# A change to a kernel

A Trainium2 kernel in raw Bass. Each change is traced through the code before it is run; then its result is given, and at the end why.

## The inputs

From the reference program:

~~~python
D_MODEL = 1024
BATCH = 1
SEQ = 256
DEPTH = 1
GRID_W = 64
MEM_LEN = 256
MEM_HEADS = 4
MEM_HEAD_DIM = 128
HEAD_DIM = 64
NA_HEADS = 8
NA_WIN_ROWS = 8
NA_WIN_COLS = 16
DIL_GROUPS = ((128, 1), (512, 4), (2048, 16))
DIL_HEADS_PER_GROUP = 4
DIL_HEADS = DIL_HEADS_PER_GROUP * len(DIL_GROUPS)
DIL_BLOCK = 128
T5_BUCKETS = 32
T5_MAX_DIST = 1024
N_EXPERTS = 32
TOP_K = 4
D_FF = D_MODEL
SWIGLU_ALPHA = 1.702
SWIGLU_LIMIT = 7.0
MOE_BLOCK = 128
RMS_EPS = 1e-6
NEG_INF = -1e30
N_BRANCH = 3
WIDTH_A = NA_HEADS * HEAD_DIM
WIDTH_B = DIL_HEADS * HEAD_DIM
WIDTH_B_OUT = DIL_HEADS_PER_GROUP * HEAD_DIM
WIDTH_C = MEM_HEADS * MEM_HEAD_DIM
IN_COLS = 3 * WIDTH_A + 3 * WIDTH_B + WIDTH_C + N_BRANCH * D_MODEL
kernel_name = "hybrid_gated_na_dilated_mem_moe_encoder"
_drawn_inputs = setup_inputs
def setup_inputs(seed: int = 0) -> dict:
    key = jax.random.key(seed)
    ks = jax.random.split(key, 24)
    f32 = jnp.float32
    nrm = lambda k, shape, s: jax.random.normal(k, shape, f32) * s
    L = DEPTH
    return {
        "x": nrm(ks[0], (BATCH, SEQ, D_MODEL), 1.0),
        "mem": nrm(ks[1], (BATCH, MEM_LEN, D_MODEL), 1.0),
        "attn_norm_g": 1.0 + nrm(ks[2], (L, D_MODEL), 0.02),
        "mem_norm_g": 1.0 + nrm(ks[3], (L, D_MODEL), 0.02),
        "w_in": nrm(ks[4], (L, D_MODEL, IN_COLS), D_MODEL ** -0.5),
        "w_mem_kv": nrm(ks[5], (L, D_MODEL, 2 * WIDTH_C), D_MODEL ** -0.5),
        "na_rpb": nrm(ks[6], (L, NA_HEADS, 2 * NA_WIN_ROWS - 1, 2 * NA_WIN_COLS - 1), 0.2),
        "t5_rel_bias": nrm(ks[7], (T5_BUCKETS, DIL_HEADS), 0.2),
        "w_branch_a": nrm(ks[8], (L, WIDTH_A, D_MODEL), WIDTH_A ** -0.5),
        "w_branch_b": nrm(ks[9], (L, WIDTH_B_OUT, D_MODEL), WIDTH_B_OUT ** -0.5),
        "w_branch_c": nrm(ks[10], (L, WIDTH_C, D_MODEL), WIDTH_C ** -0.5),
        "w_out": nrm(ks[11], (L, D_MODEL, D_MODEL), D_MODEL ** -0.5),
        "ffn_norm_g": 1.0 + nrm(ks[12], (L, D_MODEL), 0.02),
        "router_w": nrm(ks[13], (L, D_MODEL, N_EXPERTS), D_MODEL ** -0.5),
        "router_b": nrm(ks[14], (L, N_EXPERTS), 0.01),
        "expert_w_gate_up": nrm(ks[15], (L, N_EXPERTS, D_MODEL, 2 * D_FF), D_MODEL ** -0.5),
        "expert_b_gate_up": nrm(ks[16], (L, N_EXPERTS, 2 * D_FF), 0.02),
        "expert_w_down": nrm(ks[17], (L, N_EXPERTS, D_FF, D_MODEL), D_FF ** -0.5),
        "expert_b_down": nrm(ks[18], (L, N_EXPERTS, D_MODEL), 0.02),
        "final_norm_g": 1.0 + nrm(ks[19], (D_MODEL,), 0.02),
    }
def setup_inputs(seed=0):
    import zlib
    import numpy as np
    out = dict(_drawn_inputs(seed))
    spreads = {}
    factors = {'mem_norm_g': 5.021,
     'expert_b_gate_up': 5.124,
     'expert_b_down': 5.932,
     'final_norm_g': 8.055,
     'na_rpb': 2.867,
     't5_rel_bias': 6.426,
     'router_b': 3.416}
    for name, (base, spread) in spreads.items():
        noise = np.random.default_rng([zlib.crc32(name.encode()), seed]).standard_normal(out[name].shape)
        drawn = base * np.exp(spread * noise) if base else spread * noise
        out[name] = __import__('jax').numpy.asarray(drawn.astype(out[name].dtype))
    for name, factor in factors.items():
        out[name] = (out[name] * factor).astype(out[name].dtype)
    return out
~~~

## The kernel

This version passes the check below. Parts that the changes do not touch are left out, as marked.

~~~python
import math
from contextlib import ExitStack
import numpy as np
import concourse.bass as bass
from concourse import mybir
F32 = mybir.dt.float32
F32R = mybir.dt.float32r
I32 = mybir.dt.int32
ALU = mybir.AluOpType
ACT = mybir.ActivationFunctionType
AX_X = mybir.AxisListType.X
P = 128
D = 1024
KC = D // P
S = 256
T = S // P
MEM = 256
GRID_W, WIN_COLS, WIN_ROWS = 64, 16, 8
# ... lines 19 to 25 left out
EXPERTS, TOP_K = 32, 4
# ... lines 27 to 31 left out
BLK = 64
CHUNK = 2048
RING = 20
ARENA = 47600
# ... lines 36 to 42 stand in the diff
REL = 2 * S
IMG = 2 * P + 2
SLOTS_W = 256
FRONT = ([("mem", i) for i in range(4)] + [("in", i) for i in (15, 16)] + [("in", i) for i in range(15)]
         + [("in", i) for i in range(17, 21)]
         + [("branch_a", 0), ("in", 25), ("in", 26), ("branch_a", 1), ("in", 27), ("branch_c", 0), ("in", 28),
            ("branch_c", 1), ("in", 21), ("branch_b", 0), ("in", 22), ("in", 23), ("in", 24)]
# ... lines 50 to 55 stand in the diff
WIDE_LAST = [i + 1 for i in WIDE_FIRST]
# ... lines 57 to 62 stand in the diff
LAST_OF_B = (8, 11)
# ... lines 64 to 69 left out
STEP_SLOT = {s: i for i, s in STEP_AFTER.items()}
# ... lines 71 to 77 stand in the diff
QK_DONE, QKV_DONE = {"C": 6, "A": 10, "B": 18}, {"C": 6, "A": 12, "B": 21}
QKT = {0: 8, 1: 10, 2: 12, 3: 14, 6: 16, 7: 18, 8: 20, 9: 22, 10: 0, 11: 2, 15: 4, 16: 6}
# ... lines 80 to 85 left out
    kind, _, g = UNITS[u]
    return kind == "B" and g > 0
def image_rows(u):
    kind, j, g = UNITS[u]
    return 2 * j if kind == "A" else NA_HEADS + g * GROUP_HEADS + 2 * j
def unit_blocks(u):
    kind, j, g = UNITS[u]
# ... lines 93 to 96 left out
PART_PAIRS = ((0, 0), (1, 0), (0, 1))
def output_blocks(o):
    kind, j, _ = UNITS[last_unit_of(o)]
# ... lines 100 to 103 left out
    return gate_up_chunk(n + 1) + KC if n + 1 < EXPERTS else EXPERT_CHUNKS * EXPERTS - 4
# ... lines 105 to 111 stand in the diff
        order += [(n, *t) for t in (lent if n == LENT_TO else long if FIRST_LONG <= n < EXPERTS - 1 else short)]
        order += [(n - 1, *t) for t in (first_down if n == 1 else down if n < EXPERTS - 1 else end_down)]
# ... lines 114 to 122 left out
def build(nc, t):
    w_in = t["w_in"].rearrange("l (k p) c -> (l p) k c", p=P)
    w_mem = t["w_mem_kv"].rearrange("l (k p) c -> (l p) k c", p=P)
    w_out = t["w_out"].rearrange("l (k p) c -> (l p) k c", p=P)
# ... lines 127 to 132 left out
    with ExitStack() as ctx:
        def sb(name, shape, dt=F32):
            return ctx.enter_context(nc.sbuf_tensor(name, shape, dt))
        def sem(name):
            return ctx.enter_context(nc.semaphore(name))
        ident = sb("ident", [P, P])
        g_rows = sb("g_rows", [4 * KC, P])
        g_cols = sb("g_cols", [P, 4 * KC])
        eps = sb("eps", [P, 1])
        x = sb("x_tokens", [P, T, D])
        xn = sb("x_normed", [P, T, D])
        hHL = sb("h_T_parts", [P, 2, KC, S], F32R)
        h_at = nc.sbuf_base - 2 * KC * S * 4
        until_ranked = sb("until_ranked", [P, 512])
        rw = until_ranked[:, 0:KC * EXPERTS].rearrange("p (k e) -> p k e", k=KC)
# ... lines 148 to 156 left out
        MOE0 = RING * CHUNK
        arena = nc.alloc_sbuf_tensor_at("arena", [P, ARENA], F32, offset=base)
        ring = arena[:, 0:RING * CHUNK].rearrange("p (r c) -> p r c", r=RING)
        def split_at(name, at, *dims):
            return nc.alloc_sbuf_tensor_at(name, [P, *dims], F32R, offset=base + 4 * at)
        def area(off, *dims):
            n = int(np.prod(dims))
            assert off + n <= ARENA
            flat = arena[:, off:off + n]
            if len(dims) == 2:
                return flat.rearrange("p (a b) -> p a b", a=dims[0])
            if len(dims) == 3:
                return flat.rearrange("p (a b c) -> p a b c", a=dims[0], b=dims[1])
            if len(dims) == 4:
                return flat.rearrange("p (a b c d) -> p a b c d", a=dims[0], b=dims[1], c=dims[2])
            return flat
# ... lines 173 to 175 left out
        v_at, qk_at = stats_at + 256, QK_SLOT * CHUNK
# ... lines 177 to 189 left out
        mem_n = area(GATE_SLOT * CHUNK, T, D)
        t5_rows = area(GATE_SLOT * CHUNK, REL)[0:DIL_HEADS, :]
# ... lines 192 to 208 stand in the diff
            half = v[:, :, 0:512] if lo >= 512 else mv
            return half[:, :, lo % 512:lo % 512 + width]
# ... lines 211 to 213 left out
        place = [MOE0]
        def moe(*dims):
# ... lines 216 to 228 stand in the diff
        wT_sel = moe(S)[0:EXPERTS, :]
        pick = split_at("pick", place[0], 2, 2 * BLK)
# ... lines 231 to 235 left out
        tmp_a, tmp_b, count = moe(T, EXPERTS), moe(T, EXPERTS), moe(EXPERTS)
        w_sel, keys = moe(T, EXPERTS), moe(T, EXPERTS + 4)
# ... lines 238 to 243 stand in the diff
        final = xn[:]
        ps = ctx.enter_context(nc.psum_tensor("ps", [P, 8, 512], F32))
        landed = [sem(f"landed{i}") for i in range(RING)]
        lent_in = {c: sem(f"lent_in{c}") for c in LENT}
        sums_open, overflow_added = sem("sums_open"), sem("overflow_added")
        first_in, t5_in_done, consts_in = sem("first_in"), sem("t5_in_done"), sem("consts_in")
# ... lines 250 to 257 left out
        chunk_used = sem("chunk_used")
        gcols_ps, gcols_ok = sem("gcols_ps"), sem("gcols_ok")
        t5_ps, t5_copied = sem("t5_ps"), sem("t5_copied")
        rstd_ready, x1T_act, x1T_dve, parts_ps, parts_in, square_parts = (
            sem("rstd_ready"), sem("x1T_act"), sem("x1T_dve"), sem("parts_ps"), sem("parts_in"), sem("square_parts"))
        x1_turned = sem("x1_turned")
        high_ready, low_ready = sem("high_ready"), sem("low_ready")
        normed, tile_normed = sem("normed"), sem("tile_normed")
        ones_ready, first_half_in = sem("ones_ready"), sem("first_half_in")
        turned = sem("turned")
        h_high, h_low = sem("h_high"), sem("h_low")
        sums_ready = sem("sums_ready")
# ... lines 270 to 275 stand in the diff
        pv_done, out_high, out_low = sem("pv_done"), sem("out_high"), sem("out_low")
# ... lines 277 to 288 left out
        dve_chain = sem("dve_chain")
# ... lines 290 to 300 stand in the diff
                       LENT[0]: [bias_flat[:, 0:512], bias_flat[:, 512:1024], until_ranked[:], until_routed],
# ... lines 302 to 313 left out
        def bcast(ap, axis, n):
            dims = [list(d) for d in ap.ap]
            return bass.AP(ap.tensor, ap.offset, dims[:axis] + [[0, n]] + dims[axis:])
# ... lines 317 to 329 left out
        def _(sp):
            def load_weights(e, j, m, r):
# ... lines 332 to 336 left out
                sp.dma_start(ring[:, r:r + m, :].rearrange("p r c -> p (r c)"), src).then_inc(landed[r], 16)
            def lend(c, first, n, place):
                e, j, _ = TRANSFERS[c]
                src = w_gu[bass.ds(e, 1), :, j * CHUNK + 512 * first:j * CHUNK + 512 * (first + n)].rearrange("o p c -> (o p) c")
                sp.dma_start(place, src).then_inc(lent_in[c], 16)
            for tt in range(T):
                sp.dma_start(mem_raw[:, tt, :], t["mem"].rearrange("b (t p) d -> (b p) t d", p=P)[:, tt, :]).then_inc(mem_in[tt], 16)
            sp.dma_start(ident[:], t["ident"]).then_inc(first_in, 16)
            sp.dma_start(g_rows[:], t["g_rows"]).then_inc(first_in, 16)
            for i in range(NF):
                if i == 1:
                    sp.dma_start(x[:], t["x"].rearrange("b (p t) d -> (b p) t d", p=P)).then_inc(x_in, 16)
# ... lines 349 to 355 stand in the diff
                if i in WIDE_FIRST or i in WIDE_LAST:
                    late = int(i in WIDE_LAST)
# ... lines 358 to 365 stand in the diff
                else:
                    src, dst = w_br[kind][:, :, n * 512:(n + 1) * 512], dst.rearrange("p (k c) -> p k c", k=4)
# ... lines 368 to 374 stand in the diff
                    if c == MEM_V_SLOT:
                        sp.wait_ge(branch_evac, 4)
                    if c == QK_SLOT:
                        sp.wait_ge(chunk_used, ONLY_B + 1)
# ... lines 379 to 381 left out
                if i == FRONT_RING - 1:
                    sp.dma_start(na_mask[:], t["na_mask"]).then_inc(consts_in, 16)
                    sp.dma_start(earlier, t["earlier"]).then_inc(consts_in, 16)
                    sp.dma_start(stack4[:], t["stack4"]).then_inc(consts_in, 16)
# ... lines 386 to 401 left out
            def load_bias():
                for part in range(2):
                    for h in range(2):
                        row = EXPERTS * (2 * part + h)
                        sp.dma_start(bias_raw[row:row + EXPERTS], b_gu[0].rearrange("e (b h c) -> h e b c", b=2, h=2)[h]
                                     ).then_inc(bias_in, 16)
# ... lines 408 to 416 stand in the diff
# ... lines 417 to 421 left out
            for c, (_, _, m) in TRANSFERS.items():
                if c < RING or c in LENT:
                    continue
                sp.wait_ge(chunk_used, NF + c - RING + m)
# ... lines 426 to 435 left out
            with sp.If(0 < n_over):
                sp.dma_start(far_iota, bass.AP(t["iota"].tensor, 0, [[0, P], [1, D]])).then_inc(iota_in, 16)
                with sp.Fori(0, MAX_OVERFLOW) as b:
                    with sp.If(b < n_over):
                        e_b = sp.value_load(ovf[0:1, bass.ds(b, 1)], min_val=0, max_val=EXPERTS - 1)
                        sp.wait_ge(chunk_used, b * EXPERT_CHUNKS + (NF + ALL_CHUNKS))
# ... lines 442 to 448 left out
        def _(pool):
            for i in range(NF):
                if i:
# ... lines 452 to 462 stand in the diff
            def mm(out, lhsT, rhs, start, stop, **kw):
                return nc.tensor.matmul(out, lhsT, rhs, start=start, stop=stop, **kw)
            def turn(src, m, first_bank):
                pe.wait_ge(normed, m + 1)
                for k in range(KC):
                    for tt in range(T):
                        last = nc.tensor.transpose(ps[:, first_bank + k // 2, (k % 2) * S + tt * P:(k % 2) * S + (tt + 1) * P],
                                                   src[:, tt, k * P:(k + 1) * P], ident[:])
                    if k % 2:
                        last.then_inc(turned, 1)
            pe.wait_ge(ones_ready, 1)
# ... lines 474 to 481 stand in the diff
                if u:
                    pe.wait_ge(scores_drained, u)
                else:
                    pe.wait_ge(h_low, 8)
# ... lines 486 to 516 left out
            def attend(u):
# ... lines 518 to 541 left out
                if kind == "C":
                    for hh in range(2):
                        for kt in range(T):
                            h = 2 * j + hh
# ... lines 546 to 562 stand in the diff
                    pe.wait_ge(high_ready, 2 * i + 1 + k // (kc // 2))
                if a == 2 and k == 0:
                    pe.wait_ge(low_ready, i + 1)
            def turn_merged(q):
                pe.wait_ge(merged_ready, q + 1)
                for k in range(2):
                    for tt in range(T):
# ... lines 570 to 607 stand in the diff
                w = [part.rearrange("p (k c) -> p k c", k=4) for part in (high_of(i), low_of(i))]
                bank = PLAIN[i - late] % 2
                for tt in range(T):
                    if not late and tt == 1 and i:
                        pe.wait_ge(front_evac, PLAIN[i])
                    for a, (ha, wa) in enumerate(PART_PAIRS):
                        for k in range(4):
                            if tt == 0:
                                parts_of_chunk(i, a, k, 4)
                            last = mm(ps[:, (bank + tt) % 2, :], h[:, ha, 4 * late + k, tt * P:(tt + 1) * P], w[wa][:, k, :],
                                      not late and a == 0 and k == 0, late == 1 and a == 2 and k == 3)
                    if late and tt == 0:
# ... lines 620 to 629 stand in the diff
                    pe.wait_ge(t5_in_done, 48)
                    mm(ps[0:DIL_HEADS, 7, :], t5_in[:], onehot[:], True, True).then_inc(t5_ps, 1)
                if kind.startswith("branch"):
                    pe.wait_ge(scores_drained, NU)
                    if i - PLAIN[i]:
                        pe.wait_ge(branch_evac, i - PLAIN[i])
                    pe.wait_ge(out_low, {"branch_a": 6, "branch_c": 2, "branch_b": 8}[kind])
                    outs = {"branch_a": (2, 3, 4, 5), "branch_c": (0, 1), "branch_b": (6, 7)}[kind]
                    high = [b + a for b, n_blocks in map(output_blocks, outs) for a in range(n_blocks)]
# ... lines 639 to 651 left out
                    last.then_inc(chunk_used, 1)
                elif i in WIDE_FIRST or i in WIDE_LAST:
                    if i in WIDE_FIRST:
# ... lines 655 to 669 stand in the diff
# ... lines 670 to 672 left out
                    if 0 <= s - PV_LAG < NU:
# ... lines 674 to 684 stand in the diff
                cols = slice(256 * half, 256 * half + 256)
                mm(ps[:, 7, cols], ident[:], x[:, 1, 512 + 256 * half:768 + 256 * half], half == 0, False, skip_group_check=True)
            open_half_with_x(0)
            pe.wait_ge(parts_in, 1)
# ... lines 689 to 857 left out
        def _(act):
# ... lines 859 to 867 left out
# ... lines 868 to 880 stand in the diff
                    act.wait_ge(chunk_used, i - 1)
                for h in range(2):
                    half = slice(h * CHUNK // 2, (h + 1) * CHUNK // 2)
                    nc.scalar.copy(high_of(i)[:, half], raw_of(i)[:, half]).then_inc(high_ready, 1)
            act.wait_ge(eps_ready, 1)
# ... lines 886 to 892 stand in the diff
            high_part(1)
            def exps(u):
# ... lines 895 to 897 left out
                for hh in range(2):
                    for tt in range(T):
                        p = scores[:, u % 4, hh, tt, 0:P if own_parity(u) else S]
                        last = nc.scalar.activation(p, p, ACT.Exp, bias=neg_max[:, o, 2 * hh + tt:2 * hh + tt + 1],
                                                    accum_out=exp_sum[:, u, 2 * hh + tt:2 * hh + tt + 1])
# ... lines 903 to 911 left out
            def move_wide(i, tt):
# ... lines 913 to 922 left out
                e.then_inc(front_evac, 1)
            for i, (kind, n) in enumerate(FRONT):
                if i == 1:
                    high_of_turned(hHL, 1, 1, range(4, 8))
                if i in WIDE_LAST:
                    act.wait_ge(wide_done, WIDE_LAST.index(i) + 1)
                    move_wide(i, 0)
# ... lines 930 to 936 stand in the diff
                if i in WIDE_LAST:
                    act.wait_ge(chunk_used, i + 1)
                    move_wide(i, 1)
                elif kind in ("mem", "in") and i not in WIDE_FIRST:
                    act.wait_ge(chunk_used, i + 1)
# ... lines 942 to 961 left out
# ... lines 962 to 971 stand in the diff
                    u = s - TURN_LAG
                    if 0 <= u < NU:
# ... lines 974 to 977 left out
                        nc.scalar.copy(pT[:, u % 2, 1, 0:k], ps[:, 7, 0:k * S].rearrange("p (k q) -> p k q", k=k)).then_inc(pT_act, 1)
# ... lines 979 to 983 left out
                    if 0 <= u < NU and u == last_unit_of(OUTPUT_OF[u]):
                        o = OUTPUT_OF[u]
# ... lines 986 to 1008 stand in the diff
# ... lines 1009 to 1011 left out
            nc.scalar.copy(bias_parts[:], bias_raw[:]).then_inc(bias_high, 1)
# ... lines 1013 to 1065 left out
        def _(dve):
# ... lines 1067 to 1078 left out
            def low_of_turned(parts, turn_no, gain, banks, first=0):
                for q, bank in enumerate(banks, first):
# ... lines 1081 to 1094 stand in the diff
                    return vec.tensor_tensor(m, g, y, ALU.mult)
                link(vec.tensor_tensor(g, g, y, ALU.mult))
                return vec.tensor_tensor(m, m, g, ALU.add)
            vec.memset(eps[:], EPS).then_inc(eps_ready, 1)
# ... lines 1099 to 1105 stand in the diff
                else:
                    dve.wait_ge(first_half_in, 16)
# ... lines 1108 to 1114 stand in the diff
            vec.tensor_copy(t5_rows, ps[0:DIL_HEADS, 7, :]).then_inc(t5_copied, 1)
            for i, (kind, n) in enumerate(FRONT):
                if kind in ("branch_a", "branch_c"):
                    dve.wait_ge(chunk_used, i + 1)
                    dve.wait_ge(front_evac, PLAIN[i])
                    merge(ps[:, 2:4, :], int(kind != "branch_c"), 512 * n, 512, kind == "branch_c").then_inc(branch_evac, 1)
                if ONLY_B <= i < OUT0:
                    q = i - ONLY_B
                    dve.wait_ge(chunk_used, ONLY_B + 1)
                    dve.wait_ge(front_evac, PLAIN[i + 1])
                    b = 2 + 2 * (q // 2)
# ... lines 1126 to 1146 stand in the diff
                    s = STEP_AFTER[i]
                    if s < NU:
# ... lines 1149 to 1155 left out
                        for tt in range(T):
                            src = ps[:, 2:4, tt * S:(tt + 1) * S]
                            dst = src if kind_u == "A" else scores[:, s % 4, :, tt, :]
# ... lines 1159 to 1204 left out
                    if 0 <= u < NU and u == last_unit_of(OUTPUT_OF[u]):
                        dve.wait_ge(out_high, OUTPUT_OF[u] + 1)
                        high, low, src = output_parts(OUTPUT_OF[u])
                        vec.tensor_tensor(low, src, high.bitcast(F32), ALU.subtract).then_inc(out_low, 1)
            link(vec.memset(logits[:, :, EXPERTS:], SENTINEL))
            link(vec.memset(keys[:, :, EXPERTS:], -NO_SLOT))
            vec.memset(b_tmp[:], 0.0).then_inc(gu_drained, 1)
# ... lines 1212 to 1218 stand in the diff
                link(vec.scalar_tensor_tensor(logits[:, tt, 0:EXPERTS], ps[:, 0, 128 + tt * EXPERTS:128 + (tt + 1) * EXPERTS],
                                              rstd[:, 2, tt:tt + 1], rb[:], ALU.mult, ALU.add))
            for tt in range(T):
                link(vec.max(top8[:, tt, :], logits[:, tt, :]))
            vec.tensor_scalar(neg_top, top8[:, :, 0], -1.0, None, ALU.mult).then_inc(top_ready, 1)
# ... lines 1224 to 1332 left out
    half = T5_BUCKETS // 2
# ... lines 1334 to 1348 left out
    col = np.arange(GRID_W)
# ... lines 1350 to 1383 left out
~~~

## The check

Each version is built for the chip and then run in the instruction-level simulator with its race detector on. The run must end, and the outputs must be finite and agree with the reference within bounds. A version can fail by a data race, a semaphore race, a deadlock, NaN or inf, wrong values, a read of memory that it has not written, or a refusal by the build. The simulator fills memory that was never written with NaN and refuses most reads of bytes that still belong to an earlier tile. The race detector takes semaphore waits and drains, with what follows from them, as order. Queue order serves between TensorE's matmuls and transposes, except in the row-tile case below; on another engine it does not order a compute instruction's write after an earlier compute instruction's read, whatever the distance. It also counts as data races, when nothing orders them, two engines on one PSUM bank and 32-partition quadrant, reads included; two matmuls from different row tiles of one tiling mode into one bank and quadrant; and two Pool instructions in which different Q7 cores both read or both write the same 16 partitions, the cores being counted from each operand's start partition. A wait on an engine's compute instruction covers its earlier compute instructions. Most reads of SBUF or PSUM bytes last written under another tensor's name are refused, padding included.

## Change 1, to the kernel above

~~~diff
--- before.py
+++ after.py
@@ -36,7 +36,7 @@
 MEM_V_SLOT, SCORE_SLOT, GATE_SLOT, QK_SLOT = 7, 8, 10, 17
 FRONT_SLOT, FRONT_RING = 12, 4
 HIGH_SLOTS = (11, 16)
-LATE_HIGHS = {40: 0, 41: 1}
+LATE = {40: 1, 41: 0}
 IMAGES = 3
 EXPERT_CHUNKS = 12
 MAX_OVERFLOW = S * TOP_K // BLK
@@ -50,6 +50,7 @@
          + [("out", i) for i in range(4)])
 NF = len(FRONT)
 OUT0 = NF - 4
+assert tuple(LATE) == (NF - 2, NF - 1)
 LAST_A, ONLY_B = FRONT.index(("branch_a", 1)), FRONT.index(("branch_b", 0))
 WIDE = (("mem", 2), ("in", 4), ("in", 12), ("in", 17), ("in", 19), ("in", 25))
 WIDE_FIRST = [i for i, chunk in enumerate(FRONT) if chunk in WIDE]
@@ -57,6 +58,7 @@
 assert all(FRONT[i + 1] == (FRONT[i][0], FRONT[i][1] + 1) for i in WIDE_FIRST)
 PLAIN = [sum(not kind.startswith("branch") for kind, _ in FRONT[:i]) for i in range(NF + 1)]
 MERGE_BANK = (6, 7, 2, 3)
+OUT_BANK = ((PLAIN[OUT0] % 2, (PLAIN[OUT0] + 1) % 2), (6, 7))
 UNITS = [("C", 0, 0), ("C", 1, 0)] + [("A", j, 0) for j in range(4)] + [("B", j, g) for j in range(2) for g in range(3)]
 NU = len(UNITS)
 OUTPUT_OF = [0, 1, 2, 3, 4, 5, 6, 6, 6, 7, 7, 7]
@@ -71,7 +73,7 @@
 DOWN_BIAS_AT = {10: (0, 0), 11: (0, 1), 12: (1, 0), 13: (1, 1)}
 IMAGE_AFTER = {u: 9 if u < 2 + IMAGES else STEP_SLOT[u - IMAGES] + FRONT_RING for u in range(2, NU)}
 EARLY_AFTER = {8: (0,), 12: (2,), 16: (4,), 20: (6,), 34: (8,), 36: (7,), 38: (17,)}
-FIRST_LAP = {10: 39, 14: 40, 16: 40, 12: NF, 18: NF}
+FIRST_LAP = {12: 38, 10: 39, 14: 40, 16: 40, 18: 40, 19: NF}
 FIRST_LONG = 4
 LENT_TO = 6
 LENT = tuple(EXPERT_CHUNKS * LENT_TO + j for j in (1, 2, 3))
@@ -105,7 +107,7 @@
 def transfers():
     short, long, down = [(j, 2) for j in range(0, KC, 2)], [(0, 4), (4, 4)], [(KC, 2), (KC + 2, 2)]
     end_down = [(KC, 2), (KC + 2, 1), (KC + 3, 1)]
-    first_down = [(KC, 1), (KC + 1, 1), (KC + 2, 2)]
+    first_down = [(KC + j, 1) for j in range(4)]
     order = [(0, 0, 2), (0, 2, 2), (0, 4, 2), (0, 6, 1), (0, 7, 1)]
     for n in range(1, EXPERTS):
         lent = [(0, 4), (4, 1), (5, 1), (6, 1), (7, 1)]
@@ -192,17 +194,21 @@
         scores = ring[:, SCORE_SLOT:SCORE_SLOT + 2, :].rearrange("p a (b h t k) -> p (a b) h t k", b=2, h=2, t=2)
         qkP = split_at("attention_parts", qk_at, 24, S)
         mkP = split_at("memory_parts", MEM_V_SLOT * CHUNK + T * MEM_HEADS * MEM_HD, MEM_HEADS, MEM)
-        mergedHL = split_at("merged_T_parts", qk_at + 8 * S, 2, KC, S)
+        mergedHL = split_at("merged_T_parts", qk_at + 8 * S, 2, 2, KC // 2, S)
         mHL = split_at("mem_T_parts", qk_at + 8 * S, 2, KC, MEM)
         w_high = [split_at("w_high", HIGH_SLOTS[0] * CHUNK, CHUNK), split_at("w_high_odd", HIGH_SLOTS[1] * CHUNK, CHUNK)]
         w_low = [split_at(f"w_low{'abcd'[r]}", (FRONT_SLOT + r) * CHUNK, CHUNK) for r in range(FRONT_RING)]
         late_high = nc.alloc_sbuf_tensor_at("late_high", [P, 2, CHUNK], F32R, offset=h_at)
+        late_raw = area(MOE0, 2, CHUNK)
+        late_low = split_at("late_low", MOE0, 2, CHUNK)
         def raw_of(i):
+            if i in LATE:
+                return late_raw[:, LATE[i], :]
             return ring[:, FRONT_SLOT + i % FRONT_RING, :]
         def high_of(i):
-            return late_high[:, LATE_HIGHS[i], :] if i in LATE_HIGHS else w_high[i % 2][:]
+            return late_high[:, LATE[i], :] if i in LATE else w_high[i % 2][:]
         def low_of(i):
-            return w_low[i % FRONT_RING][:]
+            return late_low[:, LATE[i], :] if i in LATE else w_low[i % FRONT_RING][:]
         def gate_cols(buf, lo, width):
             if buf:
                 return gates[:, :, lo:lo + width]
@@ -216,13 +222,11 @@
             at = place[0]
             place[0] += int(np.prod(dims))
             return area(at, *dims)
-        x1T = area(MOE0, KC, S)
-        sq_tmp = xn[:, :, 0:SLOTS_W]
+        x1T = xn[:].rearrange("p t c -> p (t c)").rearrange("p (k s) -> p k s", k=KC)
         P_pair, PW = moe(T, 2 * BLK), moe(T, 2 * BLK)
         WT = moe(2, S)
         ends_le = area(place[0], MAX_OVERFLOW, EXPERTS)
         gate_c, up_c = moe(512), moe(512)
-        iota, part_sums = moe(BLK), moe(T, 4)
         router_parts = area(place[0], S)
         sig = moe(512)
         y_sb, aT = gate_c, moe(4, P)
@@ -238,6 +242,8 @@
         okeys = moe(T, EXPERTS)
         extra, ends = moe(EXPERTS), moe(EXPERTS)
         ovf_f = moe(MAX_OVERFLOW)
+        assert place[0] >= MOE0 + 2 * CHUNK
+        iota, part_sums = moe(BLK), moe(T, 2)
         behind_work = area(ARENA - CHUNK, CHUNK)
         assert place[0] <= ARENA - CHUNK
         final_g, far_iota, b_dn = x[:, 0, :], x[:, 1, :], x[0:EXPERTS, 1, :]
@@ -270,6 +276,8 @@
         sq_done, std_ready = sem("sq_done"), sem("std_ready")
         probs_exp = sem("probs_exp")
         front_evac, wide_done = sem("front_evac"), sem("wide_done")
+        late_in = {i: sem(f"late_in{i}") for i in LATE}
+        rw_scaled = sem("rw_scaled")
         scores_ready, scores_drained = sem("scores_ready"), sem("scores_drained")
         max_ready, exp_done, inverse_ready, divided = sem("max_ready"), sem("exp_done"), sem("inverse_ready"), sem("divided")
         probs_turned, pT_dve, pT_act = sem("probs_turned"), sem("pT_dve"), sem("pT_act")
@@ -290,11 +298,14 @@
         eps_ready = sem("eps_ready")
         block = ctx.enter_context(nc.Block())
         def front_landed(eng, i):
-            eng.wait_ge(landed[FRONT_SLOT + i % FRONT_RING], 16 * (i // FRONT_RING + 1))
+            if i in LATE:
+                eng.wait_ge(late_in[i], 16)
+            else:
+                eng.wait_ge(landed[FRONT_SLOT + i % FRONT_RING], 16 * (i // FRONT_RING + 1))
         def ring_slot(c):
             return c % RING
         def front_fills(r):
-            return len(range(r - FRONT_SLOT, NF, FRONT_RING)) if FRONT_SLOT <= r < FRONT_SLOT + FRONT_RING else 0
+            return len(range(r - FRONT_SLOT, NF - len(LATE), FRONT_RING)) if FRONT_SLOT <= r < FRONT_SLOT + FRONT_RING else 0
         x_flat = x[:].rearrange("p t c -> p (t c)")
         bias_flat = bias_raw[:].rearrange("p b c -> p (b c)")
         lent_pieces = {LENT[2]: [behind_work[:, 512 * i:512 * (i + 1)] for i in range(4)],
@@ -349,7 +360,7 @@
                     sp.dma_start(t5_in[0:T5_BUCKETS, :], t["t5_rel_bias"]).then_inc(t5_in_done, 16)
                     sp.dma_start(t5_in[T5_BUCKETS:T5_BUCKETS + 3, :], t["group_of_head"]).then_inc(t5_in_done, 16)
                     sp.dma_start(onehot[:], t["bucket_onehot"]).then_inc(t5_in_done, 16)
-                if i >= FRONT_RING:
+                if FRONT_RING <= i and i not in LATE:
                     sp.wait_ge(chunk_used, i - FRONT_RING + 1)
                 kind, n = FRONT[i]
                 dst = raw_of(i)
@@ -358,8 +369,11 @@
                     first = (n - late) * SLOTS_W
                     src = {"mem": w_mem, "in": w_in}[kind][:, 4 * late:4 * late + 4, first:first + 2 * SLOTS_W]
                     dst = dst.rearrange("p (k c) -> p k c", k=4)
-                elif kind in ("mem", "in", "out"):
-                    src = {"mem": w_mem, "in": w_in, "out": w_out}[kind][:, :, n * SLOTS_W:(n + 1) * SLOTS_W]
+                elif kind == "out":
+                    src = w_out[:, 4 * (n // 2):4 * (n // 2) + 4, 512 * (n % 2):512 * (n % 2) + 512]
+                    dst = dst.rearrange("p (k c) -> p k c", k=4)
+                elif kind in ("mem", "in"):
+                    src = {"mem": w_mem, "in": w_in}[kind][:, :, n * SLOTS_W:(n + 1) * SLOTS_W]
                     dst = dst.rearrange("p (k c) -> p k c", k=KC)
                 elif kind == "branch_b":
                     src, dst = w_br[kind], dst.rearrange("p (k c) -> p k c", k=2)
@@ -368,7 +382,7 @@
                 if i == 0:
                     sp.dma_start(dst[:, 0:KC // 2], src[:, 0:KC // 2]).then_inc(first_half_in, 16)
                     dst, src = dst[:, KC // 2:], src[:, KC // 2:]
-                sp.dma_start(dst, src).then_inc(landed[FRONT_SLOT + i % FRONT_RING], 16)
+                sp.dma_start(dst, src).then_inc(late_in[i] if i in LATE else landed[FRONT_SLOT + i % FRONT_RING], 16)
                 for c in EARLY_AFTER.get(i, ()):
                     if c == SCORE_SLOT:
                         sp.wait_ge(pv_done, NU)
@@ -408,9 +422,10 @@
             sp.wait_ge(merged_ready, 4)
             sp.dma_start(iota, bass.AP(t["iota"].tensor, 0, [[0, P], [1, BLK]])).then_inc(iota_in, 16)
             for c, used in FIRST_LAP.items():
+                if used == NF:
+                    sp.wait_ge(chunk_used, NF - 1)
+                    load_bias()
                 sp.wait_ge(chunk_used, used)
-                if c == 12:
-                    load_bias()
                 load_weights(*TRANSFERS[c], ring_slot(c))
             sp.wait_ge(normed, 3)
             sp.wait_ge(tile_normed, 1)
@@ -452,11 +467,12 @@
                     front_landed(pool, i)
                 for h in range(2):
                     half = slice(h * CHUNK // 2, (h + 1) * CHUNK // 2)
-                    pool.wait_ge(high_ready, 2 * i + h + 1)
+                    pool.wait_ge(high_ready, 2 * i + h + 1 if i else 2)
                     last = nc.gpsimd.tensor_tensor(low_of(i)[:, half], raw_of(i)[:, half],
                                                    high_of(i)[:, half].bitcast(F32), ALU.subtract)
                 last.then_inc(low_ready, 1)
             pool.wait_ge(rstd_ready, 1)
+            pool.wait_ge(parts_ps, 1)
             nc.gpsimd.tensor_scalar(by_row(xn, 0), rows_of(x, 0), rstd[:, 2, 0:1], None, ALU.mult).then_inc(normed, 1)
         @block.tensor
         def _(pe):
@@ -474,8 +490,8 @@
             for _ in range(WARM):
                 mm(ps[:, 5, 0:P], ones, ones, True, True)
             pe.wait_ge(first_in, 32)
-            nc.tensor.transpose(ps[:, 6, 0:4 * KC], g_rows[:], ident[0:4 * KC, 0:4 * KC]).then_inc(gcols_ps, 1)
-            turn(mem_n, 0, 0)
+            nc.tensor.transpose(ps[:, 3, 0:4 * KC], g_rows[:], ident[0:4 * KC, 0:4 * KC]).then_inc(gcols_ps, 1)
+            turn(mem_n, 0, 4)
             def head_scores(u):
                 kind, j, g = UNITS[u]
                 pe.wait_ge(front_evac, QK_DONE[kind])
@@ -546,17 +562,16 @@
                             last = mm(ps[:, 4 + o % 2, hh * S:(hh + 1) * S], mv[:, kt, h * P:(h + 1) * P],
                                       pT[:, u % 2, hh, kt, :], kt == 0, kt == T - 1)
                 last.then_inc(pv_done, 1)
-            def turn_x1(s):
-                pe.wait_ge(front_evac, PLAIN[OUT0 + s + 1])
-                for k in range(2):
-                    for tt in range(T):
-                        last = nc.tensor.transpose(ps[:, 2 + s, k * S + tt * P:k * S + (tt + 1) * P],
-                                                   x[:, tt, (2 * s + k) * P:(2 * s + k + 1) * P], ident[:])
-                last.then_inc(x1_turned, 1)
+            def turn_x1(ks, tt, evacuated, at):
+                pe.wait_ge(front_evac, PLAIN[OUT0] + evacuated)
+                for n, k in enumerate(ks):
+                    bank, col = at(n)
+                    last = nc.tensor.transpose(ps[:, bank, col:col + P], x[:, tt, k * P:(k + 1) * P], ident[:])
+                return last
             def router_part(s):
                 pe.wait_ge(x1T_dve if s % 2 else x1T_act, s // 2 + 1)
                 for k in range(2):
-                    last = mm(ps[32 * s:32 * s + EXPERTS, 6, 0:S], rw[:, 2 * s + k, :], x1T[:, 2 * s + k, :], k == 0, k == 1)
+                    last = mm(ps[32 * s:32 * s + EXPERTS, OUT_BANK[0][1], 0:S], rw[:, 2 * s + k, :], x1T[:, 2 * s + k, :], k == 0, k == 1)
                 return last
             def parts_of_chunk(i, a, k, kc):
                 if a == 0 and k % (kc // 2) == 0:
@@ -570,38 +585,51 @@
                         last = nc.tensor.transpose(ps[:, MERGE_BANK[q], k * S + tt * P:k * S + (tt + 1) * P],
                                                    xn[:, tt, (2 * q + k) * P:(2 * q + k + 1) * P], ident[:])
                 last.then_inc(turned, 1)
-            def products(i, h, weights_out, turn_no=None):
+            def products(i, h, weights_out):
                 w = [part.rearrange("p (k c) -> p k c", k=KC) for part in (high_of(i), low_of(i))]
                 for b in range(2):
                     for a, (ha, wa) in enumerate(PART_PAIRS):
                         for k in range(KC):
                             if b == 0:
                                 parts_of_chunk(i, a, k, KC)
-                                if turn_no is not None and a < 2 and k % 2 == 0:
-                                    pe.wait_ge(h_low if a else h_high, 4 * turn_no + k // 2 + 1)
                             if weights_out:
                                 lhsT, rhs = w[wa][:, k, b * P:(b + 1) * P], h[:, ha, k, :]
                             else:
                                 lhsT, rhs = h[:, ha, k, b * P:(b + 1) * P], w[wa][:, k, :]
                             last = mm(ps[:, PLAIN[i] % 2, b * S:(b + 1) * S], lhsT, rhs, a == 0 and k == 0, a == 2 and k == KC - 1)
                 last.then_inc(chunk_used, 1)
-            def first_output():
-                i = OUT0
-                w = [part.rearrange("p (k c) -> p k c", k=KC) for part in (high_of(i), low_of(i))]
-                order = [(a, k, b) for b in range(T) for a in range(2) for k in range(4)]
-                order += [(2, k, b) for b in range(T) for k in range(4)]
-                for q in (2, 3):
-                    order += [(a, k, b) for a in range(3) for k in (2 * q, 2 * q + 1) for b in range(T)]
+            def first_products():
+                w = [part.rearrange("p (k c) -> p k c", k=KC) for part in (high_of(0), low_of(0))]
+                order = [(a, k, b) for b in range(2) for a in range(2) for k in range(KC)]
+                order += [(2, k, b) for b in range(2) for k in range(KC)]
                 for step, (a, k, b) in enumerate(order):
                     ha, wa = PART_PAIRS[a]
-                    if (a, k, b) == (0, 4, 0):
-                        turn_merged(3)
                     if b == 0:
-                        parts_of_chunk(i, a, k, KC)
+                        parts_of_chunk(0, a, k, KC)
                         if a < 2 and k % 2 == 0:
-                            pe.wait_ge(h_low if a else h_high, 8 + k // 2 + 1)
-                    last = mm(ps[:, PLAIN[i] % 2, b * S:(b + 1) * S], mergedHL[:, ha, k, b * P:(b + 1) * P], w[wa][:, k, :],
-                              step == 0, (a, k) == (2, KC - 1), skip_group_check=True)
+                            pe.wait_ge(h_low if a else h_high, k // 2 + 1)
+                    last = mm(ps[:, 0, b * S:(b + 1) * S], w[wa][:, k, b * P:(b + 1) * P], mHL[:, ha, k, :], step == 0, (a, k) == (2, KC - 1),
+                              skip_group_check=True)
+                last.then_inc(chunk_used, 1)
+            def out_products(i):
+                late, half = (i - OUT0) // 2, (i - OUT0) % 2
+                w = [part.rearrange("p (k c) -> p k c", k=4) for part in (high_of(i), low_of(i))]
+                pe.wait_ge(h_low, 8 + 2 + 2 * late)
+                for tt in range(T):
+                    if i == OUT0 and tt:
+                        pe.wait_ge(front_evac, PLAIN[OUT0])
+                    for a, (ha, wa) in enumerate(PART_PAIRS):
+                        for k in range(4):
+                            if tt == 0:
+                                parts_of_chunk(i, a, k, 4)
+                            last = mm(ps[:, OUT_BANK[half][tt], :], mergedHL[:, late, ha, k, tt * P:(tt + 1) * P], w[wa][:, k, :],
+                                      not late and a == 0 and k == 0, late == 1 and a == 2 and k == 3)
+                    if late and tt == 0:
+                        last.then_inc(wide_done, 1)
+                        if half:
+                            for t in range(T):
+                                last_turn = turn_x1(range(4), t, 1 + t, lambda k: (2 + k // 2, (k % 2) * S + t * P))
+                            last_turn.then_inc(x1_turned, 1)
                 last.then_inc(chunk_used, 1)
             def wide_products(i, h):
                 late = int(i in WIDE_LAST)
@@ -620,10 +648,7 @@
                         last.then_inc(wide_done, 1)
                 last.then_inc(chunk_used, 1)
             for i, (kind, n) in enumerate(FRONT):
-                if i == 0:
-                    pe.wait_ge(h_low, 1)
                 if i == 1:
-                    pe.wait_ge(gcols_ok, 1)
                     turn(xn, 1, 4)
                 if i == 4:
                     pe.wait_ge(h_low, 8)
@@ -655,15 +680,17 @@
                         pe.wait_ge(front_evac, PLAIN[i] - 1)
                     wide_products(i, {"mem": mHL, "in": hHL}[kind])
                 else:
-                    if i >= 2:
+                    if 2 <= i <= OUT0:
                         pe.wait_ge(front_evac, PLAIN[i] - 1)
-                    if i == OUT0:
-                        first_output()
+                    if i == 0:
+                        first_products()
+                    elif kind == "out":
+                        out_products(i)
                     else:
-                        products(i, {"mem": mHL, "in": hHL, "out": mergedHL}[kind],
-                                 (kind == "mem" and n < 2) or (kind == "in" and n in QKT), {0: 0}.get(i))
-                if i > OUT0:
-                    turn_x1(i - OUT0 - 1)
+                        products(i, {"mem": mHL, "in": hHL}[kind],
+                                 (kind == "mem" and n < 2) or (kind == "in" and n in QKT))
+                if i == OUT0:
+                    turn_merged(3)
                 if i in STEP_AFTER:
                     s = STEP_AFTER[i]
                     if s < NU:
@@ -674,11 +701,15 @@
                         attend(s - PV_LAG)
                 if ONLY_B < i < OUT0:
                     turn_merged(i - ONLY_B - 1)
-            turn_x1(3)
-            pe.wait_ge(consts_in, 96)
-            for c in range(4):
+            turn_x1(range(4, 8), 0, 3, lambda n: (4, n * P)).then_inc(x1_turned, 1)
+            pe.wait_ge(rw_scaled, 1)
+            router_part(0)
+            turn_x1((4, 5), 1, 4, lambda n: (5, n * P)).then_inc(x1_turned, 1)
+            turn_x1((6, 7), 1, 5, lambda n: (2, n * P)).then_inc(x1_turned, 1)
+            for c in range(1, 4):
                 last = router_part(c)
             last.then_inc(parts_ps, 1)
+            pe.wait_ge(consts_in, 96)
             def open_with_x(tt, hn):
                 return mm(ps[:, 4 + 2 * tt + hn, :], ident[:], x[:, tt, 512 * hn:512 * (hn + 1)], True, False, skip_group_check=True)
             def open_half_with_x(half):
@@ -868,13 +899,14 @@
             def high_of_turned(parts, turn_no, gain, banks, first=0):
                 for q, bank in enumerate(banks, first):
                     act.wait_ge(turned, 4 * turn_no + q + 1)
-                    if gain is None:
-                        last = nc.scalar.copy(parts[:, 0, 2 * q:2 * q + 2, :], ps[:, bank, :].rearrange("p (k t) -> p k t", k=2))
-                    else:
-                        for k in (2 * q, 2 * q + 1):
-                            last = nc.scalar.mul(parts[:, 0, k, :], ps[:, bank, (k % 2) * S:(k % 2 + 1) * S],
-                                                 g_cols[:, gain * KC + k:gain * KC + k + 1])
+                    for k in (2 * q, 2 * q + 1):
+                        last = nc.scalar.mul(parts[:, 0, k, :], ps[:, bank, (k % 2) * S:(k % 2 + 1) * S],
+                                             g_cols[:, gain * KC + k:gain * KC + k + 1])
                     last.then_inc(h_high, 1)
+            def high_of_merged(q):
+                act.wait_ge(turned, 8 + q + 1)
+                nc.scalar.copy(mergedHL[:, q // 2, 0, 2 * (q % 2):2 * (q % 2) + 2, :],
+                               ps[:, MERGE_BANK[q], :].rearrange("p (k t) -> p k t", k=2)).then_inc(h_high, 1)
             def high_part(i):
                 front_landed(act, i)
                 if i >= 2:
@@ -886,7 +918,7 @@
             nc.scalar.activation(sumsq[:, 3, 0:1], eps[:], ACT.Sqrt)
             square_sums(mem_raw, mem_n, 0, arrive=mem_in)
             act.wait_ge(gcols_ok, 1)
-            high_of_turned(mHL, 0, 0, range(4))
+            high_of_turned(mHL, 0, 0, range(4, 8))
             act.wait_ge(x_in, 16)
             square_sums(x, xn, 1)
             act.wait_ge(high_ready, 2)
@@ -930,7 +962,7 @@
                 merging = ONLY_B < i < OUT0
                 if i in STEP_AFTER and 0 <= STEP_AFTER[i] - TURN_LAG < NU:
                     divide(STEP_AFTER[i] - TURN_LAG)
-                if i + 2 < NF and not merging:
+                if i + 2 < NF and not merging and i != OUT0:
                     high_part(i + 2)
                 if i - 1 in STEP_AFTER and STEP_AFTER[i - 1] in LAST_OF_B:
                     exps(STEP_AFTER[i - 1])
@@ -962,10 +994,11 @@
                     e.then_inc(front_evac, 1)
                 if merging:
                     q = i - ONLY_B - 1
-                    high_of_turned(mergedHL, 2, None, MERGE_BANK[q:q + 1], q)
+                    high_of_merged(q)
                     high_part(i + 2)
                     if i == OUT0 - 1:
-                        high_of_turned(mergedHL, 2, None, MERGE_BANK[3:], 3)
+                        high_part(OUT0 + 2)
+                        high_of_merged(3)
                         nc.scalar.activation(sumsq[:, 3, 0:1], eps[:], ACT.Sqrt)
                 if i in STEP_AFTER:
                     s = STEP_AFTER[i]
@@ -986,23 +1019,26 @@
                         act.wait_ge(pv_done, u + 1)
                         high, _, src = output_parts(o)
                         nc.scalar.copy(high, src).then_inc(out_high, 1)
-            for c in range(4):
-                act.wait_ge(front_evac, PLAIN[OUT0 + c + 1])
-                if c:
-                    act.wait_ge(square_parts, c)
-                for tt in range(T):
-                    last = nc.scalar.activation(sq_tmp[:, tt, :], x[:, tt, c * SLOTS_W:(c + 1) * SLOTS_W], ACT.Square,
-                                                accum_out=part_sums[:, tt, c:c + 1])
-                last.then_inc(square_parts, 1)
-                if c % 2 == 0:
-                    act.wait_ge(x1_turned, c + 1)
-                    for k in (2 * c, 2 * c + 1):
-                        last = nc.scalar.mul(x1T[:, k, :], ps[:, 2 + c, (k % 2) * S:(k % 2 + 1) * S],
-                                             g_cols[:, 2 * KC + k:2 * KC + k + 1])
-                    last.then_inc(x1T_act, 1)
+            def squares(tt, half, evacuated):
+                act.wait_ge(front_evac, PLAIN[OUT0] + evacuated)
+                if tt or half:
+                    act.wait_ge(square_parts, 2 * half + tt)
+                nc.scalar.activation(ps[:, OUT_BANK[0][0], :], x[:, tt, 512 * half:512 * half + 512], ACT.Square,
+                                     accum_out=part_sums[:, tt, half:half + 1]).then_inc(square_parts, 1)
+            squares(0, 0, 1)
+            squares(1, 0, 2)
+            act.wait_ge(x1_turned, 1)
+            nc.scalar.copy(x1T[:, 0:2, :], ps[:, 2, :].rearrange("p (k t) -> p k t", k=2)).then_inc(x1T_act, 1)
+            squares(0, 1, 3)
+            act.wait_ge(x1_turned, 2)
+            nc.scalar.copy(x1T[:, 4:8, 0:P], ps[:, 4, :].rearrange("p (k t) -> p k t", k=4))
+            act.wait_ge(x1_turned, 3)
+            nc.scalar.copy(x1T[:, 4:6, P:2 * P], ps[:, 5, 0:2 * P].rearrange("p (k t) -> p k t", k=2)).then_inc(x1T_act, 1)
+            squares(1, 1, 5)
             act.wait_ge(sums_ready, 1)
             nc.scalar.activation(rstd[:, 2, :], sumsq[:, 2, :], ACT.Sqrt, scale=1.0 / D, bias=eps[:, 0:1]).then_inc(std_ready, 1)
             act.wait_ge(rstd_ready, 1)
+            act.wait_ge(parts_ps, 1)
             nc.scalar.mul(by_row(xn, 1), rows_of(x, 1), rstd[:, 2, 1:2]).then_inc(tile_normed, 1)
             act.wait_ge(top_ready, 1)
             for tt in range(T):
@@ -1081,14 +1117,16 @@
                     dve.wait_ge(h_high, 4 * turn_no + q + 1)
                     high = parts[:, 0, 2 * q:2 * q + 2, :].bitcast(F32)
                     src = ps[:, bank, :].rearrange("p (k t) -> p k t", k=2)
-                    if gain is None:
-                        last = vec.tensor_tensor(parts[:, 1, 2 * q:2 * q + 2, :], src, high, ALU.subtract)
-                    else:
-                        for k in range(2):
-                            c = gain * KC + 2 * q + k
-                            last = vec.scalar_tensor_tensor(parts[:, 1, 2 * q + k, :], src[:, k, :], g_cols[:, c:c + 1],
-                                                            high[:, k, :], ALU.mult, ALU.subtract)
+                    for k in range(2):
+                        c = gain * KC + 2 * q + k
+                        last = vec.scalar_tensor_tensor(parts[:, 1, 2 * q + k, :], src[:, k, :], g_cols[:, c:c + 1],
+                                                        high[:, k, :], ALU.mult, ALU.subtract)
                     last.then_inc(h_low, 1)
+            def low_of_merged(q):
+                dve.wait_ge(h_high, 8 + q + 1)
+                ks = slice(2 * (q % 2), 2 * (q % 2) + 2)
+                vec.tensor_tensor(mergedHL[:, q // 2, 1, ks, :], ps[:, MERGE_BANK[q], :].rearrange("p (k t) -> p k t", k=2),
+                                  mergedHL[:, q // 2, 0, ks, :].bitcast(F32), ALU.subtract).then_inc(h_low, 1)
             def merge(y, gate_buf, lo, width, add):
                 m, g = xn[:, :, lo:lo + width], gate_cols(gate_buf, lo, width)
                 if not add:
@@ -1099,7 +1137,7 @@
             vec.memset(ones, 1.0).then_inc(ones_ready, 1)
             normalise(mem_raw, mem_n, 0)
             dve.wait_ge(gcols_ps, 1)
-            vec.tensor_copy(g_cols[:], ps[:, 6, 0:4 * KC]).then_inc(gcols_ok, 1)
+            vec.tensor_copy(g_cols[:], ps[:, 3, 0:4 * KC]).then_inc(gcols_ok, 1)
             for h in range(2):
                 if h:
                     front_landed(dve, 0)
@@ -1108,7 +1146,7 @@
                 half = slice(h * CHUNK // 2, (h + 1) * CHUNK // 2)
                 vec.tensor_copy(high_of(0)[:, half], raw_of(0)[:, half]).then_inc(high_ready, 1)
             dve.wait_ge(gcols_ok, 1)
-            low_of_turned(mHL, 0, 0, range(4))
+            low_of_turned(mHL, 0, 0, range(4, 8))
             normalise(x, xn, 1)
             low_of_turned(hHL, 1, 1, range(4, 8))
             dve.wait_ge(t5_ps, 1)
@@ -1126,21 +1164,30 @@
                     merge(ps[:, b:b + 2, (q % 2) * SLOTS_W:(q % 2 + 1) * SLOTS_W], 1, q * SLOTS_W, SLOTS_W, True
                           ).then_inc(merged_ready, 1)
                     if q:
-                        low_of_turned(mergedHL, 2, None, MERGE_BANK[q - 1:q], q - 1)
+                        low_of_merged(q - 1)
                     if q == 3:
-                        low_of_turned(mergedHL, 2, None, MERGE_BANK[3:], 3)
-                if kind == "out":
-                    dve.wait_ge(chunk_used, i + 1)
-                    xs = x[:, :, n * SLOTS_W:(n + 1) * SLOTS_W]
-                    vec.tensor_tensor(xs, xs, ps[:, PLAIN[i] % 2, :].rearrange("p (t c) -> p t c", t=2), ALU.add
-                                      ).then_inc(front_evac, 1)
-                    if n in (1, 3):
-                        dve.wait_ge(x1_turned, n + 1)
-                        for k in (2 * n, 2 * n + 1):
-                            last = vec.tensor_scalar(x1T[:, k, :], ps[:, 2 + n, (k % 2) * S:(k % 2 + 1) * S],
-                                                     g_cols[:, 2 * KC + k:2 * KC + k + 1], None, ALU.mult)
-                        last.then_inc(x1T_dve, 1)
-                    if n == 3:
+                        low_of_merged(3)
+                if i == 8:
+                    dve.wait_ge(consts_in, 96)
+                    vec.tensor_tensor(rw, rw, bcast(g_cols[:, 2 * KC:3 * KC], 2, EXPERTS), ALU.mult).then_inc(rw_scaled, 1)
+                if kind == "out" and n >= 2:
+                    half = n - 2
+                    for tt in range(T):
+                        if tt:
+                            dve.wait_ge(chunk_used, i + 1)
+                        else:
+                            dve.wait_ge(wide_done, len(WIDE_LAST) + half + 1)
+                        width = 256 if half and tt else 512
+                        for first in range(0, 512, width):
+                            xs = x[:, tt, 512 * half + first:512 * half + first + width]
+                            vec.tensor_tensor(xs, xs, ps[:, OUT_BANK[half][tt], first:first + width], ALU.add
+                                              ).then_inc(front_evac, 1)
+                        if half and not tt:
+                            dve.wait_ge(x1_turned, 1)
+                            vec.tensor_copy(x1T[:, 2:4, :], ps[:, 3, :].rearrange("p (k t) -> p k t", k=2)).then_inc(x1T_dve, 1)
+                    if half:
+                        dve.wait_ge(x1_turned, 4)
+                        vec.tensor_copy(x1T[:, 6:8, P:2 * P], ps[:, 2, 0:2 * P].rearrange("p (k t) -> p k t", k=2)).then_inc(x1T_dve, 1)
                         dve.wait_ge(square_parts, 4)
                         vec.tensor_reduce(sumsq[:, 2, :], part_sums, AX_X, ALU.add).then_inc(sums_ready, 1)
                 if i in STEP_AFTER:
@@ -1212,7 +1259,7 @@
             dve.wait_ge(std_ready, 3)
             vec.reciprocal(rstd[:, 2, :], rstd[:, 2, :]).then_inc(rstd_ready, 1)
             dve.wait_ge(parts_ps, 1)
-            vec.tensor_copy(router_parts, ps[:, 6, 0:S]).then_inc(parts_in, 1)
+            vec.tensor_copy(router_parts, ps[:, OUT_BANK[0][1], 0:S]).then_inc(parts_in, 1)
             dve.wait_ge(rstd_ready, 1)
             dve.wait_ge(router_ps, 1)
             for tt in range(T):
~~~

### Trace

1. Hunks in order.
 - `LATE = {40: 1, 41: 0}`: the two halves of `late_high` swap owners, and an assert is added.
 - `OUT_BANK`, `FIRST_LAP` and `first_down` (four transfers of one slot) are new or changed.
 - `mergedHL` is reshaped to [2,2,4,S]. `late_raw`/`late_low` are added at MOE0. `x1T` moves onto `xn`, `sq_tmp` goes, and `iota`/`part_sums` move.
 - New semaphores are `late_in` and `rw_scaled`. `front_landed` and `front_fills` follow them.
 - SP: no slot wait for 40/41, new `w_out` slices, and `load_bias` moves.
 - Pool: chunk 0 waits `high_ready` 2, and `parts_ps` is waited before `xn` is written.
 - PE: gain columns go to bank 3, mem turns to banks 4-7; `first_products` and `out_products` are new, `turn_x1` is changed; router parts go to OUT_BANK[0][1].
 - ACT: `high_of_merged`, early `high_part(40)`, and squares into PSUM.
 - DVE: `low_of_merged`, `rw` scaling at i=8, out evacuation in pieces, and copies into `x1T`.

2. Constants. FRONT has 4+2+15+4+13 = 38 entries, then 4, so NF=42, OUT0=38, ONLY_B=34. The assert (40, 41) holds. Five entries before 38 are branches, so PLAIN[38]=33 and OUT_BANK=((1,0),(6,7)).

3. Start of PE. Turn 0 now writes banks 4-7, and turn 1 at i=1 writes the same banks. Can it overwrite unread data? `first_products` waits `h_low` up to 4 (a=1, k=6, b=0), and each low waited for its high. Both readers are done. The removed `h_low` 1 wait protected bank 0, which no longer holds turned data. Bank 3 is read by DVE for `g_cols`. The `h_low` increments come later on DVE, and a wait on an engine's compute instruction covers its earlier compute instructions, so the dropped `gcols_ok` wait leaves no gap.

4. `first_products` flags. Start is set at step 0 only and clears the bits of bank 0. The b=1 columns then find clear bits and overwrite, as the Trainium skill's PSUM page states for two groups in one bank. The order has 32+16 = 48 products, each (a,k,b) once.

5. Chunk 0 on Pool. `2 * i + h + 1 if i else 2` waits for both DVE increments. The second raw half is covered by DVE's landing wait.

6. Late chunks. SP issues 40 and 41 with no `chunk_used` wait. What lives at MOE0..MOE0+4096 until then? The layout lines of the attention buffers are left out. Before i=40, SP has waited `pv_done` NU (slot 8, after 34), `branch_evac` 4 (slot 7, after 36) and `chunk_used` 35 (slot 17, after 38). Attention data, the gates of branch_c and the branch products are therefore finished. The printed MOE writers, such as the `keys` memset, follow DVE's `chunk_used` 42. `iota` and `part_sums` start beyond the area by the new assert. The full space sum cannot be formed.

7. Names: SP writes arena through `late_raw`; Pool reads `late_raw` and writes `late_low` at the same bytes after both ACT halves; PE reads `late_low`. `late_high[1]` covers hHL[:,1]. `high_part(40)` waits `chunk_used` 39, past the last hHL product, 37.

8. Does that wait hang ACT? It stands before `high_of_merged(3)`. Chunk 38 needs `h_low` 10 (q=0,1), `high_ready` 78 (set at ACT i=36), `low_ready` 39 and `front_evac` 33. ACT gives the last before its merging branch at i=37. PE turns q=3 only after chunk 38. There is no cycle. Chunk 40 needs `h_low` 12, which follows.

9. Output banks. Chunk 38 tt=0 goes to bank 1 after `front_evac` 32, and tt=1 to bank 0 after 33. Chunk 39 goes to banks 6 and 7, which held merged q=0,1 and were read by `h_low` 10. Chunks 40 and 41 accumulate there with no start, and nothing else writes those banks between. `wide_done` stands at 6 before; 40 and 41 make 7 and 8, matching `len(WIDE_LAST) + half + 1`. K halves and column halves match the `w_out` slices and the `mergedHL` index `[late, ha, k]`.

10. `front_evac` after 33: 34 and 35 for half 0, 36 for half 1 tt 0, 37 and 38 for the two 256-wide pieces. DVE waited 33 at q=3, so ACT's and DVE's increments do not mix. `turn_x1` waits 34, 35, 36, 37, 38 for exactly the columns it reads.

11. Turned banks. Banks 2 and 3 were free at `h_low` 12. Bank 4 is free after `merged_ready` 4, bank 5 likewise. The second use of bank 2 follows `router_part(0)`, whose `x1T_act` 1 wait covers ACT's read. ACT squares write bank 1 after DVE's 34; router parts write bank 0 after 35. No bank has two engines unordered. The later bank 0 output follows `parts_in`.

12. `x1T` on `xn`: PE's `turn_merged(3)` read precedes `x1_turned` 1, on which ACT and DVE wait. `router_part(3)` reads k=6,7: the second half by `x1T_dve` 2, the first by the earlier `x1T_act` 2. Pool and ACT overwrite `xn` only after `parts_ps`.

13. Could this tail hang? DVE waits `x1_turned` 4 after giving 38. PE needs 36-38, `rw_scaled` and `x1T_act` 1; ACT needs 35 and `x1_turned` 1. Each is given earlier.

14. Gain: `x1T` is unscaled, and `rw` is multiplied by g_cols 16..23 broadcast over 32, the same product up to rounding. DVE waits `consts_in` 96 at i=8; three of the six loads are printed at SP i=3, the others are left out. PE waits `rw_scaled`.

15. First lap. Slots 12,13 held chunks 36,37: 38 serves. Slots 10,11: chunk 38's high, 39. Slots 14,15: 38,39, so 40. Slot 16: chunk 39's high, 40. Slot 18 is `mergedHL[:,0]`, last read by 39: 40. Slot 19 is its second half: 42. Front fills are 10 per slot. `load_bias` waits only 41; the place of `bias_raw` is left out.

16. Forecast: no printed line gives a fault. The riskiest new access is the ungated load of chunks 40 and 41 into MOE0, closed by SP's earlier `chunk_used` 35, `pv_done` and `branch_evac` waits. Next come the `consts_in` wait at i=8 and the early bias load, both resting partly on unseen lines. A pass is expected.

Verdict before the run: it passes the check (chance of passing: 79 in 100).

### Result

The version passed the check. It also gave the right result on a Trainium2 chip.

## Why change 1 passed

A near version failed with a data race:

~~~text
RaceCondition: Single-core race (core 0)
WRITE(x_normed) without proper synchronization with prior op READ(x_normed) which is PE instruction #1785, but this WRITE is only synchronized with PE instructions through #1782.
Prior Instruction I-2870 :  PE Matmult wait:S[x1T_act]>=2 out=[dt.float32@ps_set+262144:[[4096, 32], [1, 256]]] in=[dt.float32@x_normed_set+1024:[[2048, 128], [1, 256]], dt.float32@until_ranked_set+128:[[512, 128], [1, 32]]] start_tensor_calc=True stop_tensor_calc=False tile_size=(128, 32) tile_position=(0, 64) 
[cut]
~~~

From that version to this one:

~~~diff
--- before.py
+++ after.py
@@ -473,4 +473,5 @@
                 last.then_inc(low_ready, 1)
             pool.wait_ge(rstd_ready, 1)
+            pool.wait_ge(parts_ps, 1)
             nc.gpsimd.tensor_scalar(by_row(xn, 0), rows_of(x, 0), rstd[:, 2, 0:1], None, ALU.mult).then_inc(normed, 1)
         @block.tensor
@@ -1038,4 +1039,5 @@
             nc.scalar.activation(rstd[:, 2, :], sumsq[:, 2, :], ACT.Sqrt, scale=1.0 / D, bias=eps[:, 0:1]).then_inc(std_ready, 1)
             act.wait_ge(rstd_ready, 1)
+            act.wait_ge(parts_ps, 1)
             nc.scalar.mul(by_row(xn, 1), rows_of(x, 1), rstd[:, 2, 1:2]).then_inc(tile_normed, 1)
             act.wait_ge(top_ready, 1)
~~~

The easiest place to break was `x1T`, which this change moves onto `xn`. The normalise writes to `xn` by Pool and ACT overwrite it while PE's router products may still be reading.

Before those writes Pool and ACT waited on `rstd_ready`. Its chain (`sums_ready`, `square_parts` 4, DVE's `x1_turned` 4) reaches PE only up to the last `turn_x1`, likely #1782. `router_part(1)` to `router_part(3)` come later. #1785 matches the first product of `router_part(2)`: it waits `x1T_act` 2, starts at element 1024 (k=4, 4*256), takes `rw` at 128 (4*32) and sits at tile position (0, 64).

Element 1024 opens the second token row of `xn`, so the writer is likely ACT's `nc.scalar.mul(by_row(xn, 1), ...)`. The message names no writing engine, and `by_row` is not printed. Pool's write of row 0 has the same gap against `router_part(1)` (k=2, 3); that pair is not in the message.

Both added `wait_ge(parts_ps, 1)` lines close it, because `parts_ps` is raised by the last product of `router_part(3)` and a wait on an engine's compute instruction covers its earlier compute instructions. The rule, from the check's terms and the message: a write after another engine's read needs a semaphore path from that read. Before the change `x1T` lay in `area(MOE0, KC, S)`, so these writes did not touch it.

The trace in hindsight. Step 12 decided it: "Pool and ACT overwrite `xn` only after `parts_ps`" is exactly what the near version lacked. The final step ranked the `MOE0` load as the riskiest access; the near version's race was in `xn` instead, which step 12 had already closed. Step 7 is loose in one point: Pool writes the first half of `late_low` after `high_ready` 2i+1, that is after ACT's first half alone, and only the second half waits for both; as each half touches only its own bytes, nothing follows from it. Steps 6, 14, 15 and 16 rested partly on left-out lines: the attention layout, three of the six `consts_in` loads, and the place of `bias_raw`. The pass settles for the simulator that the early loads, the `consts_in` wait at i=8 and `load_bias` after `chunk_used` 41 neither race nor hang; the chip run shows a right result there, not an absence of every race.

To carry over. When a buffer is moved onto another that is later overwritten, check that each overwriting engine waits on a semaphore raised after the last read of the moved buffer, not merely on one raised after its inputs were produced.
